# A change to a kernel

A Trainium2 kernel in raw Bass. Each change is traced through the code before it is run; then its result is given, and at the end why.

## The inputs

From the reference program:

~~~python
D_MODEL = 1024
BATCH = 1
SEQ = 256
DEPTH = 2
BLOCK = 128
EPS = 1e-6
NEG = -1e30
MLA_HEADS = 8
MLA_Q_RANK = 256
MLA_KV_RANK = 128
MLA_NOPE = 64
MLA_ROPE = 32
MLA_V = 64
MLA_WIDTH = MLA_HEADS * MLA_V
ROPE_THETA = 10000.0
SWA_HEADS = 8
SWA_KV_HEADS = 2
SWA_GROUP = SWA_HEADS // SWA_KV_HEADS
SWA_HEAD_DIM = 64
SWA_WINDOW = 128
SWA_WIDTH = SWA_HEADS * SWA_HEAD_DIM
SWA_KV_WIDTH = SWA_KV_HEADS * SWA_HEAD_DIM
DIFF_HEADS = 4
DIFF_HEAD_DIM = 64
DIFF_WIDTH = DIFF_HEADS * 2 * DIFF_HEAD_DIM
REL_BUCKETS = 32
REL_MAX_DIST = 128
REL_HEADS = SWA_HEADS + DIFF_HEADS
N_BRANCH = 3
IN_SPLITS = (MLA_Q_RANK, MLA_KV_RANK, MLA_ROPE, MLA_WIDTH,
             SWA_WIDTH, SWA_KV_WIDTH, SWA_KV_WIDTH, SWA_WIDTH,
             DIFF_WIDTH, DIFF_WIDTH, DIFF_WIDTH, DIFF_WIDTH,
             N_BRANCH * D_MODEL)
IN_COLS = sum(IN_SPLITS)
N_EVEN = (DEPTH + 1) // 2
N_ODD = DEPTH // 2
LRU_WIDTH = D_MODEL // 2
LRU_BLOCKS = 8
LRU_BLOCK = LRU_WIDTH // LRU_BLOCKS
TOP_K = 2
def setup_inputs(seed=0):
    out = dict(first_inputs(seed))
    for name, value in second_inputs(seed + 1).items():
        if name != "x":
            out[name + "_2"] = value
    return out
def setup_inputs(seed=0):
    import zlib
    import numpy as np
    out = dict(_drawn_inputs(seed))
    spreads = {}
    factors = {'g_q': 4.65,
     'sink': 8.0,
     'norm_mix_2': 2.936,
     'norm_ffn_2': 2.77,
     'norm_final_2': 8.11,
     'ev_ga_b_2': 8.0,
     'ev_gx_b_2': 8.0,
     'ev_f_b_2': 15.131,
     'od_gate_b_2': 5.156,
     'od_head_norm_2': 4.667}
    for name, (base, spread) in spreads.items():
        noise = np.random.default_rng([zlib.crc32(name.encode()), seed]).standard_normal(out[name].shape)
        drawn = base * np.exp(spread * noise) if base else spread * noise
        out[name] = __import__('jax').numpy.asarray(drawn.astype(out[name].dtype))
    for name, factor in factors.items():
        out[name] = (out[name] * factor).astype(out[name].dtype)
    return out
~~~

## The kernel

This version passes the check below. Parts that the changes do not touch are left out, as marked.

~~~python
from contextlib import ExitStack
import numpy as np
import concourse.bass as bass
from concourse import mybir
F32 = mybir.dt.float32
F32R = mybir.dt.float32r
I32 = mybir.dt.int32
U32 = mybir.dt.uint32
ALU = mybir.AluOpType
ACT = mybir.ActivationFunctionType
AX_X = mybir.AxisListType.X
P = 128
# ... lines 13 to 44 left out
    before = (j < i)
    flip = np.eye(P)[::-1]
# ... lines 47 to 53 left out
        self.known, self.counts = known, {}
    def tick(self, sem, *step, by=1):
        self.counts[sem.name] = self.counts.get(sem.name, 0) + by
        self.counts[(sem.name, *step)] = self.counts[sem.name]
        return by
    def when(self, sem, *step):
        return self.known.get((sem.name, *step), 1)
def two_blocks(nc, A, C, out, known):
    _, S, D = A["x"].shape
    L = A["w_in"].shape[0]
    KD, NT = D // P, S // P
    FF = A["ev_ffn_w1_2"].shape[2]
    NE, _, FE = A["od_exp_w1_2"].shape[1:]
    SLOT, RING = 2176, 6
    ticks = Ticks(known)
    tick, when = ticks.tick, ticks.when
# ... lines 70 to 80 left out
    def sem(name):
        return ctx.enter_context(nc.semaphore(name))
    x = sb("x", KD, S)
    h = sb("h", KD, S)
    BLK = 512
    EHALF, ERING = KD * BLK // 2, 14
    POOL = EHALF * ERING
    pool = ctx.enter_context(nc.sbuf_tensor("pool", [P, POOL], F32))[:, :]
    taken = [0]
    def place(*shape):
        n = int(np.prod(shape))
        t = pool[:, taken[0]:taken[0] + n]
        taken[0] += n
        assert taken[0] <= POOL, taken[0]
        return split(t, *shape)
    expert_ring = pool
# ... lines 97 to 99 left out
    small = sb("small", 512)
    ones_sb = sb("ones", P)
# ... lines 102 to 110 left out
    tmp = sb("tmp", 2, S, within=dense)
    dense.close()
    w_hi = [sb(f"w_hi{i}", EHALF, dt=F32R) for i in range(3)]
    w_lo = [sb(f"w_lo{i}", EHALF, dt=F32R) for i in range(3)]
# ... lines 115 to 124 left out
    before, iota = mean[256], mean[128]
    flat = place(3 * KD * S)
    gates = split(flat, 24, S)
    table_up, lines = split(flat[:, 0:12 * 384], 12, 384), flat[:, 4608:5120]
    flip, onehot_sb, window_sb = flat[:, 5120:5248], flat[0:32, 5248:5760], None
    table = place(12, 384)
# ... lines 131 to 133 left out
    cq = split(cq_flat, 3, S)
# ... lines 135 to 148 left out
    taken[0] = 0
# ... lines 150 to 157 left out
    mixed = place(8, S)
    lru_w = place(2, 4, HEAD)
# ... lines 160 to 166 stand in the diff
    gstate = place(4, S)
    chunkmask, restart = place(P), place(S)
# ... lines 169 to 174 stand in the diff
    bank = [ctx.enter_context(nc.psum_tensor(f"bank{i}", [P, 512], F32))[:, :] for i in range(8)]
    vec_at, rows = {}, []
# ... lines 177 to 182 left out
    NA = rows[-1][3]
# ... lines 184 to 188 left out
    def vec(name, i, n=1):
        a = vec_at[name] + i
        return vecs[:, a:a + n]
    cursor = [0]
    def few(n):
        cursor[0] += n
# ... lines 195 to 201 stand in the diff
    lamv, lamp, lame = split(few(4 * L), 4, L), few(2 * L), few(2 * L)
    nlam, gsub = few(L), few(L)
# ... lines 204 to 213 left out
    loaded_rows, loaded_bias, loaded_tables = sem("loaded_rows"), sem("loaded_bias"), sem("loaded_tables")
# ... lines 215 to 217 left out
    lines_out, table_in = sem("lines_out"), sem("table_in")
    slot_loaded = [sem(f"slot_loaded{i}") for i in range(RING)]
    consts_set, rows_ready = sem("consts_set"), sem("rows_ready")
    psum_ready = sem("psum_ready")
    act_step, dve_step = sem("act_step"), sem("dve_step")
# ... lines 223 to 228 stand in the diff
    scored, exp_ready, prob_ready = sem("scored"), sem("exp_ready"), sem("prob_ready")
# ... lines 230 to 242 left out
    stream = []
    where = {}
    loaded_at = []
    def item(key, src, shape=None, copies=None):
        n = len(stream)
        where[key] = n
        shape = shape or tuple(src.shape[1:])
        assert int(np.prod(shape)) <= SLOT
        at = (n % RING) * SLOT
        tile = split(ring[:, at:at + int(np.prod(shape))], *shape)
        copies = copies(tile) if copies else [(tile, src)]
        stream.append((tile, copies))
        loaded_at.append((loaded_at[n - RING] if n >= RING else 0) + 16 * len(copies))
# ... lines 256 to 264 stand in the diff
                 ("vc1", 3488, 3744), ("zc", 3744, 4000), ("zc1", 4000, 4256)]
        for key, a, b in edges:
            if key == "qb":
                for i in range(2):
                    src = cols("w_in", l, a, b)
# ... lines 270 to 279 left out
            if key == "za1":
# ... lines 281 to 285 left out
                item(("ukv", l), None, (2, 512), lambda tile: [
# ... lines 287 to 292 stand in the diff
                item(("wo" + b, l, i), cols(name, l, 512 * i, 512 * i + 512))
        for i in range(4):
            item(("out", l, i), cols("w_out", l, 256 * i, 256 * i + 256))
    for key, a, b in (("xr", 0, 256), ("xr1", 256, 512), ("yr", 512, 768), ("yr1", 768, 1024), ("qf", 1024, 1280),
                      ("qf1", 1280, 1536), ("kf", 1536, 1792), ("kf1", 1792, 2048), ("vf", 2048, 2304),
                      ("vf1", 2304, 2568)):
        item((key,), cols("ev_w_in_2", 0, a, b))
    for i in range(4):
        item(("evout", i), cols("ev_w_out_2", 0, 256 * i, 256 * i + 256))
    for i in range(FF // 256):
# ... lines 303 to 311 stand in the diff
    item(("router",), cols("od_router_2", 0, 0, NE))
    written, freed_at = {}, {}
    def wrote(*key):
        tick(psum_ready, *key)
        return 1
    def psum(eng, *key):
        eng.wait_ge(psum_ready, when(psum_ready, *key))
        return bank[known.get(("bank", *key), 0)]
    def units(l):
        return [("a", l, i, True) for i in range(8)] + [("b", l, i, True) for i in range(8)] + \
               [("c", l, i, i % 2 == 1) for i in range(8)]
# ... lines 323 to 338 left out
            halves += [(2, blk - 1, 0), (2, blk - 1, 1)]
# ... lines 340 to 345 stand in the diff
            if q == nth[3, n, 1] + 2:
# ... lines 347 to 356 left out
    scratch = nc.dram_tensor("scratch", (12, 512), F32, kind="Internal").ap()
    block = ctx.enter_context(nc.Block())
    @block.tensor
    def _(pe):
# ... lines 361 to 363 left out
        def claim(group, key, freed_by, *step):
            n = order[group][turn[group] % 4]
            turn[group] += 1
            if n in busy:
                pe.wait_ge(busy[n][0], busy[n][1])
            busy[n] = (freed_by, when(freed_by, *step))
            ticks.counts[("bank", *key)] = n
            return bank[n]
        def take(*key):
            n = where[key]
# ... lines 374 to 383 stand in the diff
        def mean_square(key, n, scale, tile=sq, first=0):
            b = claim("gemm", ("ms", *key), rstd_ready, *key)
            for k in range(n):
# ... lines 387 to 396 stand in the diff
                for k in range(K):
                    m = nc.tensor.matmul(b[:, t * width:(t + 1) * width], src[:, k, t * P:t * P + P],
                                         slot[:, k, a:a + width], start=(k == 0), stop=(k == K - 1))
            m.then_inc(psum_ready, wrote(*key))
# ... lines 401 to 414 left out
        nc.tensor.matmul(b[0:12, :], rel_bias_sb, onehot_sb, start=True, stop=True)\
            .then_inc(psum_ready, wrote("lines"))
        pe.wait_ge(consts_set, when(consts_set, "ones"))
        pe.wait_ge(const_ready, when(const_ready, "lamp"))
# ... lines 419 to 430 stand in the diff
            if br == "a":
                pe.wait_ge(rope_ready, when(rope_ready, "k", l))
                pe.wait_ge(rope_ready, when(rope_ready, "q", l, i // 4))
                pe.wait_ge(proj_ready, when(proj_ready, "kn", l, i // 2))
# ... lines 435 to 469 left out
        def values(u):
# ... lines 471 to 488 left out
            m.then_inc(psum_ready, wrote("o", br, l, i))
        def run_units(us, between):
            for n, u in enumerate(us):
                scores(u)
# ... lines 493 to 520 stand in the diff
            chunk(("kr", l), "gemm", proj_ready, ("kr", l), KD, lambda k: w[:, k, P:2 * P], lambda k: h[:, k])
# ... lines 522 to 570 left out
            def gate_share(n):
                if n % 2 == 0:
                    slot[0] = take("gcols", l, n // 2)
                chunk(("gcols", l, n), "gemm", tanh_ready, ("gcols", l, n), KD,
# ... lines 575 to 582 stand in the diff
                nc.tensor.matmul(b[:, 0:S], mean[128], subsq[:, i], start=True, stop=True)\
                    .then_inc(psum_ready, wrote("ms", "sub", l, i))
# ... lines 585 to 598 left out
            for i in range(4):
                w = take("out", l, i)
# ... lines 601 to 618 stand in the diff
                release(name + "1" * j)
        pe.wait_ge(loaded_block2, when(loaded_block2, "all"))
# ... lines 621 to 633 left out
        for i in range(4):
# ... lines 635 to 641 stand in the diff
# ... lines 642 to 644 left out
        def down(w, hd, j, last=False):
# ... lines 646 to 652 left out
        def up(i):
            w1, w3 = take("f1", i), take("f3", i)
            for j in range(2):
# ... lines 656 to 661 stand in the diff
            release("f1", i)
            release("f3", i)
        up(0)
        for i in range(NF):
# ... lines 666 to 668 left out
            for j in range(2):
                pe.wait_ge(hidden_ready, when(hidden_ready, "ffn", i, j))
                m = down(w, hidden[:, (2 * i + j) % 4], j, last=(i == NF - 1 and j == 1))
            m.then_inc(psum_ready, wrote("down", i))
# ... lines 673 to 696 stand in the diff
            for t in range(NT):
                m = nc.tensor.transpose(b[:, P * t:P * t + P], kstate[:, hd, P * t:P * t + P], ident)
            m.then_inc(psum_ready, wrote("kst", hd))
            pe.wait_ge(gla_act, when(gla_act, "kst", hd))
            o2 = [claim("attn", ("go", hd, e), gla_act, "o", hd, e) for e in range(2)]
            for t in range(NT):
                tok = slice(P * t, P * t + P)
# ... lines 704 to 709 stand in the diff
                                     gscore[:, t], start=True, stop=False, skip_group_check=True)
                for q in range(2):
# ... lines 712 to 720 left out
                    if n < CHUNKS - 1:
                        r = slice(64 * q, 64 * q + 64)
                        b = claim("gemm", ("gst", hd, n), gstate_ready, hd, n)
                        nc.tensor.matmul(b[:, 0:S], kstate_t[r, hd, t], gv[r, t, S * hd:S * hd + S],
                                         start=True, stop=True).then_inc(psum_ready, wrote("gst", hd, n))
# ... lines 726 to 728 left out
        for i in range(4):
# ... lines 730 to 740 stand in the diff
        release("router")
        for name, src, ready in (("h", h, None), ("x", x, None)):
# ... lines 743 to 783 left out
        m.then_inc(item_products, tick(item_products, by=max(span(item_products), 1)))
# ... lines 785 to 852 left out
    def _(act):
        def fetch(s, dst, src, **how):
            act.dma_start(dst, src, **how).then_inc(s, tick(s, by=16))
        for dst, ap, n, end in rows:
# ... lines 857 to 870 left out
        for dst, name in ((rot, "rot"), (cos, "cos"), (sin, "sin")):
            fetch(loaded_tables, dst, C[name])
        ticks.counts[("loaded_tables", "all")] = ticks.counts["loaded_tables"]
# ... lines 874 to 883 stand in the diff
        act.wait_ge(loaded_tables, when(loaded_tables, "all"))
        def squares(key, n, src, ready):
            for k in range(n):
                act.wait_ge(*ready(k))
                nc.scalar.activation(sq[:, k], src[:, k], ACT.Square).then_inc(sq_ready, tick(sq_ready, *key, k))
# ... lines 889 to 892 left out
        def copy_out(key, dst, n=S):
            b = psum(act, *key)
            nc.scalar.activation(dst, b[0:dst.shape[0], 0:n], ACT.Copy).then_inc(proj_ready, tick(proj_ready, *key))
        def half_tanh(key, dst):
            b = psum(act, *key)
            nc.scalar.activation(dst, b[:, 0:S], ACT.Tanh, scale=0.5).then_inc(tanh_ready, tick(tanh_ready, *key))
# ... lines 899 to 926 left out
        def run_units(us, between):
            for n, u in enumerate(us):
                exps(u)
                between(n)
# ... lines 931 to 940 stand in the diff
# ... lines 941 to 965 left out
            for j in range(2):
                b = psum(act, "vc", l, j)
                nc.scalar.activation(vc[:, :, 256 * j:256 * j + 256], b.rearrange("p (t n) -> p t n", t=NT), ACT.Copy)\
# ... lines 969 to 975 stand in the diff
                b = psum(act, "out", l, c)
# ... lines 977 to 993 left out
        for name, dst in (("yr", yr), ("qf", qf), ("kf", kf)):
# ... lines 995 to 1031 left out
        act.wait_ge(psum_ready, when(psum_ready, "ms", "mix", 1))
# ... lines 1033 to 1035 left out
        ticks.counts[("loaded_gla", "all")] = ticks.counts["loaded_gla"]
# ... lines 1037 to 1049 stand in the diff
                .then_inc(gla_act, tick(gla_act, "glog", c))
# ... lines 1051 to 1054 left out
        for hd in range(4):
# ... lines 1056 to 1060 left out
            for n in range(CHUNKS):
# ... lines 1062 to 1071 stand in the diff
                    .then_inc(sq_ready, tick(sq_ready, "gla", hd, e))
                nc.scalar.activation(go[:, 2 * hd + e], b[:, 0:S], ACT.Copy).then_inc(gla_act, tick(gla_act, "o", hd, e))
# ... lines 1074 to 1080 left out
        for name, dst in (("h", h_tok), ("x", acc)):
# ... lines 1082 to 1095 left out
        m.then_inc(item_scalar, tick(item_scalar, by=max(span(item_scalar), 1)))
# ... lines 1097 to 1099 left out
        def copy_results(sem, wait, *step):
# ... lines 1101 to 1103 left out
            m.then_inc(sem, tick(sem, *step))
        with act.Fori(0, count) as i:
            for q, (w, blk, half) in enumerate(halves):
# ... lines 1107 to 1113 stand in the diff
                for step, n in after(q):
# ... lines 1115 to 1140 left out
    def _(dve):
        V = nc.vector
        def link(m):
            m.then_inc(dve_step, tick(dve_step))
            dve.wait_ge(dve_step, ticks.counts["dve_step"])
# ... lines 1146 to 1151 left out
        for t in range(NT):
            for g in range(2):
                b = psum(dve, "xT", t, g)
                V.tensor_copy(x[:, 4 * g:4 * g + 4, P * t:P * t + P], b.rearrange("p (c n) -> p c n", n=P))\
# ... lines 1156 to 1161 stand in the diff
            .then_inc(const_ready, tick(const_ready, "lines"))
        for l in range(L):
            for j in range(2):
# ... lines 1165 to 1183 stand in the diff
            V.reciprocal(rstd[:, slot], rstd[:, slot])\
# ... lines 1185 to 1187 left out
        def gate(name, dst, *key):
            dve.wait_ge(tanh_ready, when(tanh_ready, name, *key))
            V.scalar_tensor_tensor(dst, dst, 1.0, bank_of(name, *key)[:, 0:S], ALU.add, ALU.mult)\
                .then_inc(z_ready, tick(z_ready, name, *key))
# ... lines 1192 to 1232 left out
        def output(u):
# ... lines 1234 to 1240 left out
                m = V.tensor_copy(mixed[r, 4 + c], b[r, 0:S])
# ... lines 1242 to 1257 stand in the diff
            r = inverse_root("pre", l)
# ... lines 1259 to 1283 left out
            for c in range(4):
# ... lines 1285 to 1291 stand in the diff
                link(V.scalar_tensor_tensor(o["c"][:, c], o["c"][:, c], gsub[:, l:l + 1], r, ALU.mult, ALU.mult))
                V.scalar_tensor_tensor(o["c"][:, c], o["c"][:, c], 0.5, z["c"][:, c], ALU.mult, ALU.mult)\
                    .then_inc(o_ready, tick(o_ready, "c", l, c))
            for n, br in enumerate("abc"):
                for c in range(KD):
                    b = psum(dve, "wo" + br, l, c)
                    dst = h[:, c] if br == "a" else tmp[:, c % 2]
# ... lines 1299 to 1312 left out
        def normed(key, weights):
            r = inverse_root(*key)
            for k in range(KD):
                V.scalar_tensor_tensor(h[:, k], x[:, k], weights(k), r, ALU.mult, ALU.mult)\
                    .then_inc(h_ready, tick(h_ready, *key, k))
# ... lines 1318 to 1393 left out
        for n in range(2 * NF):
# ... lines 1395 to 1398 left out
            V.tensor_tensor(hidden[:, n % 4], silu[:, n % 4], bank_of("up", i, j)[:, S:2 * S], ALU.mult)\
                .then_inc(hidden_ready, tick(hidden_ready, "ffn", i, j))
        def add_sums(name, *key):
            dve.wait_ge(psum_ready, when(psum_ready, *key))
            for c in range(KD):
                V.tensor_tensor(x[:, c], bank[4 + c // 2][:, S * (c % 2):S * (c % 2) + S], x[:, c], ALU.add)\
# ... lines 1405 to 1412 stand in the diff
        V.tensor_scalar(kintra, kintra, 1.0, None, ALU.add).then_inc(gla_dve, tick(gla_dve, "one"))
# ... lines 1414 to 1417 left out
        for hd in range(4):
# ... lines 1419 to 1421 left out
        for hd in range(4):
# ... lines 1423 to 1427 left out
        for hd in range(4):
            for n in range(CHUNKS):
                if n % 2 == 0:
# ... lines 1431 to 1436 stand in the diff
                if n == 0:
                    m = V.tensor_copy(gstate[:, hd], b[:, 0:S])
                else:
                    dve.wait_ge(gstate_ready, when(gstate_ready, hd, n - 1))
# ... lines 1441 to 1446 stand in the diff
                c = 2 * hd + e
# ... lines 1448 to 1518 left out
        m.then_inc(item_vector, tick(item_vector, by=max(span(item_vector), 1)))
# ... lines 1520 to 1525 left out
            V.tensor_tensor(a, bank[(2, 3, 6, 7)[r]], a, ALU.add).then_inc(sem, tick(sem, "add", r))
# ... lines 1527 to 1533 stand in the diff
# ... lines 1534 to 1572 left out
# ... lines 1573 to 1595 stand in the diff
# ... lines 1596 to 1621 left out
def kernel(**inputs):
# ... lines 1623 to 1627 left out
    for _ in range(3):
        nc = bacc.Bacc("TRN2", target_bir_lowering=False, num_devices=1)
        A = {n: nc.dram_tensor(f"in_{n}", a.shape, mybir.dt.from_np(a.dtype), kind="ExternalInput").ap()
# ... lines 1631 to 1637 left out
~~~

## The check

Each version is built for the chip and then run in the instruction-level simulator with its race detector on. The run must end, and the outputs must be finite and agree with the reference within bounds. A version can fail by a data race, a semaphore race, a deadlock, NaN or inf, wrong values, a read of memory that it has not written, or a refusal by the build. The simulator fills memory that was never written with NaN and refuses most reads of bytes that still belong to an earlier tile.

## Change 1, to the kernel above

~~~diff
--- before.py
+++ after.py
@@ -160,7 +160,6 @@
     taken[0] = 0
     gq, gk, glog = place(4, S), place(4, S), place(4, S)
     gv = place(NT, 1024)
-    gz, go = place(8, S), place(8, S)
     qdec, kintra, kstate = place(4, S), place(4, S), place(4, S)
     kstate_t = place(4, NT, P)
     gscore = place(2, P)
@@ -169,6 +168,11 @@
     w2lr = place(512)
     lr = place(S)
     decay = place(4, 4)
+    ERING_FIRST = 8
+    assert taken[0] <= (ERING_FIRST - 2) * EHALF
+    taken[0] = (ERING_FIRST - 2) * EHALF
+    gz, go = place(8, S), place(8, S)
+    assert taken[0] <= ERING_FIRST * EHALF
     taken[0] = 0
     hidden = place(4, S)
     silu = place(4, S)
@@ -195,7 +199,7 @@
         assert cursor[0] <= 512
         return small[:, cursor[0] - n:cursor[0]]
     c_act, c_t = few(8), few(8)
-    mod, gain, gpost = few(24), few(8), few(8)
+    modsum, mod, gain, gpost = few(24), few(24), few(8), few(8)
     sink = few(L * 8)
     rel_bias_sb = few(12)[0:32, :]
     iota8 = few(8)
@@ -223,6 +227,7 @@
     x_ready, h_ready, sq_ready, rstd_ready = sem("x_ready"), sem("h_ready"), sem("sq_ready"), sem("rstd_ready")
     lame_ready, root_ready = sem("lame_ready"), sem("root_ready")
     vecs_ready, mod_ready, const_ready = sem("vecs_ready"), sem("mod_ready"), sem("const_ready")
+    ada_ready, modsum_ready, table_ready = sem("ada_ready"), sem("modsum_ready"), sem("table_ready")
     proj_ready = sem("proj_ready")
     tanh_ready = sem("tanh_ready")
     z_ready, cn_ready, rope_ready = sem("z_ready"), sem("cn_ready"), sem("rope_ready")
@@ -256,9 +261,12 @@
     def cols(name, l, a, b, k=None):
         w = A[name][l]
         return w.rearrange("(k p) n -> p k n", p=P)[:, :, a:b]
+    ADA_ORDER, ADA_VECTOR = (0, 4, 1, 5, 2, 3), 4
     for l in range(L):
-        for i in range(12):
-            item(("ada", l, i), cols("w_ada", l, 256 * i, 256 * i + 256))
+        if l == 0:
+            for i in ADA_ORDER:
+                for j in (2 * i, 2 * i + 1):
+                    item(("ada", l, j), cols("w_ada", l, 256 * j, 256 * j + 256))
         edges = [("cq", 0, 256), ("ckv", 256, 416), ("za", 416, 672), ("za1", 672, 928), ("qb", 928, 1440),
                  ("kvb", 1440, 1696), ("zb", 1696, 1952), ("zb1", 1952, 2208), ("qc", 2208, 2464),
                  ("qc1", 2464, 2720), ("kc", 2720, 2976), ("kc1", 2976, 3232), ("vc", 3232, 3488),
@@ -287,6 +295,9 @@
                     (tile[:, j].rearrange("p (h d) -> p h d", h=8), ukv[:, :, HEAD * j:HEAD * j + HEAD])
                     for j in range(2)])
         for i in range(12):
+            if i % 2 == 0 and l + 1 < L:
+                for j in (i, i + 1):
+                    item(("ada", l + 1, j), cols("w_ada", l + 1, 256 * j, 256 * j + 256))
             item(("gcols", l, i), cols("w_in", l, 4256 + 256 * i, 4512 + 256 * i))
         for b, name in (("a", "w_o_mla"), ("b", "w_o_swa"), ("c", "w_o_diff")):
             for i in range(2):
@@ -303,9 +314,9 @@
         item(("f1", i), cols("ev_ffn_w1_2", 0, 256 * i, 256 * i + 256))
         item(("f3", i), cols("ev_ffn_w3_2", 0, 256 * i, 256 * i + 256))
         item(("f2", i), A["ev_ffn_w2_2"][0][256 * i:256 * i + 256].rearrange("(k p) n -> p k n", p=P))
-    for key, a, b in (("gq", 0, 256), ("gq1", 256, 512), ("gk", 512, 768), ("gk1", 768, 1024), ("gv", 1024, 1280),
+    for key, a, b in (("gq", 0, 256), ("gq1", 256, 512), ("gk", 512, 768), ("gk1", 768, 1024), ("lr", 3072, 3088), ("gv", 1024, 1280),
                       ("gv1", 1280, 1536), ("gv2", 1536, 1792), ("gv3", 1792, 2048), ("gg", 2048, 2304),
-                      ("gg1", 2304, 2560), ("gg2", 2560, 2816), ("gg3", 2816, 3088)):
+                      ("gg1", 2304, 2560), ("gg2", 2560, 2816), ("gg3", 2816, 3072)):
         item((key,), cols("od_w_in_2", 0, a, b))
     for i in range(4):
         item(("odout", i), cols("od_w_out_2", 0, 256 * i, 256 * i + 256))
@@ -340,6 +351,9 @@
     NH = len(halves)
     assert NH % 3 == 0 and NH % ERING == 0
     nth = {hf: q for q, hf in enumerate(halves)}
+    def ring_slot(q):
+        n = (q + ERING_FIRST) % ERING
+        return expert_ring[:, EHALF * n:EHALF * n + EHALF]
     def after(q):
         steps = []
         for n in range(NBLK):
@@ -374,10 +388,12 @@
             pe.wait_ge(slot_loaded[n % RING], loaded_at[n])
             return stream[n][0]
         def release(*key):
-            freed_at[where[key]] = ticks.counts["psum_ready"]
-        def chunk(key, group, freed_by, step, K, left, right, cols=S, rows=P, base=0):
+            freed_at[where[key]] = (psum_ready, ticks.counts["psum_ready"])
+        def chunk(key, group, freed_by, step, K, left, right, cols=S, rows=P, base=0, fresh=None):
             b = claim(group, key, freed_by, *step)
             for k in range(K):
+                if fresh:
+                    pe.wait_ge(h_ready, when(h_ready, *fresh, k))
                 m = nc.tensor.matmul(b[base:base + rows, 0:cols], left(k), right(k), start=(k == 0), stop=(k == K - 1))
             m.then_inc(psum_ready, wrote(*key))
             return b
@@ -387,10 +403,10 @@
                 pe.wait_ge(sq_ready, when(sq_ready, *key, k))
                 m = nc.tensor.matmul(b[:, 0:S], mean[scale], tile[:, first + k], start=(k == 0), stop=(k == n - 1))
             m.then_inc(psum_ready, wrote("ms", *key))
-        def project(slot, key, n, freed_by, src=h, K=KD, first=0):
+        def project(slot, key, n, freed_by, src=h, K=KD, first=0, fresh=None):
             for m in range(n):
                 chunk((*key, first + m), "gemm", freed_by, (*key, first + m), K,
-                      lambda k: slot[:, k, P * m:P * m + P], lambda k: src[:, k])
+                      lambda k: slot[:, k, P * m:P * m + P], lambda k: src[:, k], fresh=fresh if m == 0 else None)
         def project_tokens(slot, key, width, freed_by, src=h, K=KD, a=0):
             b = claim("gemm", key, freed_by, *key)
             for t in range(NT):
@@ -419,12 +435,6 @@
         b = claim("gemm", ("lams",), lame_ready, "lame")
         nc.tensor.matmul(b[:, 0:2 * L], ones_sb[0:HEAD, 0:P], lamp[0:HEAD, :], start=True, stop=True)\
             .then_inc(psum_ready, wrote("lams"))
-        pe.wait_ge(table_in, when(table_in, "all"))
-        pe.wait_ge(loaded_tables, when(loaded_tables, "all"))
-        for i in range(12):
-            b = claim("gemm", ("table", i), const_ready, "table", i)
-            nc.tensor.matmul(b[:, 0:384], flip, table_up[:, i], start=True, stop=True)\
-                .then_inc(psum_ready, wrote("table", i))
         def scores(u):
             br, l, i, _ = u
             b = claim("attn", ("s", br, l, i), *((exp_ready, "exp", br, l, i) if br == "a" else (scored, br, l, i)))
@@ -493,28 +503,44 @@
                 between(n)
                 if n > 0 and us[n - 1][3]:
                     turn_probs(us[n - 1])
-                    if n > 1:
-                        pass
                     values(us[n - 1])
             turn_probs(us[-1])
             values(us[-1])
         pe.wait_ge(vecs_ready, when(vecs_ready, "c_act"))
+        def modulation(l, i):
+            b = claim("gemm", ("mod", l, i), modsum_ready, l, i)
+            pe.wait_ge(ada_ready, when(ada_ready, l, i))
+            for a in range(2):
+                for j in range(2):
+                    m = nc.tensor.matmul(b[:, 2 * a + j:2 * a + j + 1], tmp[:, a, P * j:P * j + P], ones_sb[:, 0:1],
+                                         start=True, stop=True)
+            m.then_inc(psum_ready, wrote("mod", l, i))
         for l in range(L):
-            b = claim("gemm", ("mod", l), mod_ready, "mod", l)
-            for i in range(12):
-                w = take("ada", l, i)
-                for j in range(2):
-                    for k in range(KD):
-                        m = nc.tensor.matmul(b[:, 2 * i + j:2 * i + j + 1], w[:, k, P * j:P * j + P],
-                                             c_act[:, k:k + 1], start=(k == 0), stop=(k == KD - 1))
-                m.then_inc(psum_ready, wrote("mod", l, i))
-                release("ada", l, i)
-            ticks.counts[("psum_ready", "mod", l)] = ticks.counts["psum_ready"]
+            if l == 0:
+                for i in ADA_ORDER:
+                    if i < ADA_VECTOR:
+                        modulation(l, i)
+                    else:
+                        b = claim("gemm", ("mod", l, i), modsum_ready, l, i)
+                        for a in range(2):
+                            w = take("ada", l, 2 * i + a)
+                            for j in range(2):
+                                for k in range(KD):
+                                    m = nc.tensor.matmul(b[:, 2 * a + j:2 * a + j + 1], w[:, k, P * j:P * j + P],
+                                                         c_act[:, k:k + 1], start=(k == 0), stop=(k == KD - 1))
+                        m.then_inc(psum_ready, wrote("mod", l, i))
+                        for a in range(2):
+                            release("ada", l, 2 * i + a)
             mean_square(("pre", l), KD, 1024)
-            for k in range(KD):
-                pe.wait_ge(h_ready, when(h_ready, "pre", l, k))
+            if l == 0:
+                pe.wait_ge(table_in, when(table_in, "all"))
+                pe.wait_ge(loaded_tables, when(loaded_tables, "all"))
+                for i in range(12):
+                    b = claim("gemm", ("table", i), table_ready, "table", i)
+                    nc.tensor.matmul(b[:, 0:384], flip, table_up[:, i], start=True, stop=True)\
+                        .then_inc(psum_ready, wrote("table", i))
             w = take("cq", l)
-            project(w, ("cq", l), 2, proj_ready)
+            project(w, ("cq", l), 2, proj_ready, fresh=("pre", l))
             release("cq", l)
             w = take("ckv", l)
             project(w, ("ckv", l), 1, proj_ready)
@@ -575,8 +601,12 @@
                       lambda k: slot[0][:, k, P * (n % 2):P * (n % 2) + P], lambda k: h[:, k])
                 if n % 2:
                     release("gcols", l, n // 2)
+                if n % 4 == 1 and n > 4 and l + 1 < L:
+                    modulation(l + 1, n // 4 - 1)
             slot = [None]
             run_units(units(l), gate_share)
+            if l + 1 < L:
+                modulation(l + 1, 5)
             for i in range(4):
                 b = claim("gemm", ("ms", "sub", l, i), rstd_ready, "sub", l, i)
                 pe.wait_ge(sq_ready, when(sq_ready, "sub", l, i, 0))
@@ -601,18 +631,15 @@
                 project(w, ("out", l), 2, yo_ready, first=2 * i)
                 release("out", l, i)
             mean_square(("post", l), KD, 1024)
-        def normed(key):
-            mean_square(key, KD, 1024)
-            for k in range(KD):
-                pe.wait_ge(h_ready, when(h_ready, *key, k))
-        normed(("mix", 0))
+        mean_square(("mix", 0), KD, 1024)
         for name in ("xr", "yr", "qf", "kf", "vf"):
             for j in range(2):
                 w = take(name + "1" * j)
                 if name == "vf":
                     project_tokens(w, ("vf", j), 256, proj_ready)
                 else:
-                    project(w, (name,), 2, proj_ready, first=2 * j)
+                    project(w, (name,), 2, proj_ready, first=2 * j,
+                            fresh=("mix", 0) if (name, j) == ("xr", 0) else None)
                 if name == "vf" and j == 1:
                     chunk(("flog",), "gemm", clog_ready, ("flog",), KD, lambda k: w[:, k, 256:264],
                           lambda k: h[:, k], rows=8)
@@ -635,7 +662,7 @@
             w = take("evout", i)
             project(w, ("evout",), 2, x_ready, first=2 * i, src=mixed)
             release("evout", i)
-        normed(("ffn", 0))
+        mean_square(("ffn", 0), KD, 1024)
         def clear_sums():
             for n in range(4):
                 if 4 + n in busy:
@@ -656,6 +683,8 @@
                 b = claim("gemm", ("up", i, j), hidden_ready, "ffn", i, j)
                 for a, w in enumerate((w1, w3)):
                     for k in range(KD):
+                        if i == j == a == 0:
+                            pe.wait_ge(h_ready, when(h_ready, "ffn", 0, k))
                         m = nc.tensor.matmul(b[:, S * a:S * a + S], w[:, k, P * j:P * j + P], h[:, k],
                                              start=(k == 0), stop=(k == KD - 1))
                 m.then_inc(psum_ready, wrote("up", i, j))
@@ -673,24 +702,34 @@
             release("f2", i)
         for n in range(4):
             busy[4 + n] = (x_ready, when(x_ready, "ffn", 2 * n + 1))
-        normed(("mix", 1))
-        for name, n in (("gq", 2), ("gk", 2), ("gv", 4), ("gg", 4)):
-            for j in range(n):
-                key = name + ["", "1", "2", "3"][j]
-                w = take(key)
-                if name == "gv":
-                    project_tokens(w, ("gv", j), 256, proj_ready)
-                else:
-                    project(w, (name,), 2, z_ready if name == "gg" else proj_ready, first=2 * j)
-                if key == "gg3":
-                    chunk(("lr",), "gemm", proj_ready, ("lr",), KD, lambda k: w[:, k, 256:272], lambda k: h[:, k],
-                          rows=16)
-                release(key)
+        mean_square(("mix", 1), KD, 1024)
+        for name in ("gq", "gk"):
+            for j in range(2):
+                w = take(name + "1" * j)
+                project(w, (name,), 2, proj_ready, first=2 * j, fresh=("mix", 1) if (name, j) == ("gq", 0) else None)
+                release(name + "1" * j)
+        w = take("lr")
+        chunk(("lr",), "gemm", proj_ready, ("lr",), KD, lambda k: w[:, k], lambda k: h[:, k], rows=16)
+        release("lr")
+        w = take("gv")
+        project_tokens(w, ("gv", 0), 256, proj_ready)
+        release("gv")
         pe.wait_ge(proj_ready, when(proj_ready, "lr"))
         pe.wait_ge(loaded_gla, when(loaded_gla, "all"))
         for c in range(4):
             chunk(("glog", c), "gemm", gla_act, ("glog", c), 1, lambda k: w2lr[0:16, P * c:P * c + P],
                   lambda k: lr[0:16, :])
+        for j in range(1, 4):
+            w = take("gv" + str(j))
+            project_tokens(w, ("gv", j), 256, proj_ready)
+            release("gv" + str(j))
+        def output_gate(hd, e):
+            key = "gg" + ["", "1", "2", "3"][hd]
+            w = take(key)
+            chunk(("gg", 2 * hd + e), "gemm", z_ready, ("gg", 2 * hd + e), KD,
+                  lambda k: w[:, k, P * e:P * e + P], lambda k: h[:, k])
+            if e:
+                release(key)
         for hd in range(4):
             pe.wait_ge(gla_dve, when(gla_dve, "kstate", hd))
             b = claim("gemm", ("kst", hd), gla_act, "kst", hd)
@@ -704,6 +743,7 @@
                 b = claim("gemm", ("gs", hd, t), gscore_ready, hd, t)
                 nc.tensor.matmul(b[:, 0:P], kintra[:, hd, tok], qdec[:, hd, tok], start=True, stop=True)\
                     .then_inc(psum_ready, wrote("gs", hd, t))
+                output_gate(hd, t)
                 pe.wait_ge(gscore_ready, when(gscore_ready, hd, t))
                 for e in range(2):
                     nc.tensor.matmul(o2[e][:, tok], gv[:, t, S * hd + P * e:S * hd + P * e + P],
@@ -730,11 +770,13 @@
             w = take("odout", i)
             project(w, ("odout",), 2, x_ready, first=2 * i, src=go)
             release("odout", i)
-        normed(("ffn", 1))
+        mean_square(("ffn", 1), KD, 1024)
         w = take("router")
         b = claim("gemm", ("logits",), route_ready, "logits")
         for t in range(NT):
             for k in range(KD):
+                if t == 0:
+                    pe.wait_ge(h_ready, when(h_ready, "ffn", 1, k))
                 m = nc.tensor.matmul(b[:, 8 * t:8 * t + 8], h[:, k, P * t:P * t + P], w[:, k], start=(k == 0),
                                      stop=(k == KD - 1))
         m.then_inc(psum_ready, wrote("logits"))
@@ -874,10 +916,10 @@
         act.wait_ge(consts_set, when(consts_set, "eps"))
         act.wait_ge(vecs_ready, when(vecs_ready, "all"))
         nc.scalar.activation(c_t, vec("c", 0, 8), ACT.Tanh, scale=0.5).then_inc(act_step, tick(act_step, "c"))
+        act.wait_ge(const_ready, when(const_ready, "lines"))
+        act.dma_start(scratch, lines[0:12, :]).then_inc(lines_out, tick(lines_out, "all", by=16))
         b = psum(act, "lams")
         nc.scalar.activation(lame, b[:, 0:2 * L], ACT.Exp).then_inc(lame_ready, tick(lame_ready, "lame"))
-        act.wait_ge(const_ready, when(const_ready, "lines"))
-        act.dma_start(scratch, lines[0:12, :]).then_inc(lines_out, tick(lines_out, "all", by=16))
         act.wait_ge(lines_out, when(lines_out, "all"))
         shifted = bass.AP(tensor=scratch.tensor, offset=0, ap=[[1, P], [512, 12], [1, 384]])
         act.dma_start(table_up, shifted).then_inc(table_in, tick(table_in, "all", by=16))
@@ -931,10 +973,28 @@
                 if n > 0 and us[n - 1][3]:
                     turned_out(us[n - 1])
             turned_out(us[-1])
+        def modulation(l, i):
+            b = psum(act, "mod", l, i)
+            if l > 0:
+                act.wait_ge(mod_ready, when(mod_ready, "mod", l - 1))
+            nc.scalar.activation(modsum[:, 4 * i:4 * i + 4], b[:, 0:4], ACT.Copy)\
+                .then_inc(modsum_ready, tick(modsum_ready, l, i))
+        def gate_share(l, n):
+            half_tanh(("gcols", l, n), gates[:, n])
+            if n % 4 == 1 and n > 4 and l + 1 < L:
+                modulation(l + 1, n // 4 - 1)
         for l in range(L):
             squares(("pre", l), KD, x, lambda k: (x_ready, when(x_ready, "in", NT - 1, 1) if l == 0 else
                                                   when(x_ready, "l", l - 1, k)))
+            if l == 0:
+                for i in ADA_ORDER:
+                    modulation(l, i)
             root("pre", l)
+            if l == 0:
+                for i in range(12):
+                    b = psum(act, "table", i)
+                    nc.scalar.activation(table[:, i], b[:, 0:384], ACT.Copy)\
+                        .then_inc(table_ready, tick(table_ready, "table", i))
             for c, key in enumerate((("cq", l, 0), ("cq", l, 1), ("ckv", l, 0))):
                 b = psum(act, *key)
                 name = ("q", l, c) if c < 2 else ("kv", l, 0)
@@ -969,7 +1029,9 @@
                     .then_inc(proj_ready, tick(proj_ready, "vc", l, j))
             for c in range(4):
                 half_tanh(("zc", l, c), z["c"][:, c])
-            run_units(units(l), lambda n: half_tanh(("gcols", l, n), gates[:, n]))
+            run_units(units(l), lambda n: gate_share(l, n))
+            if l + 1 < L:
+                modulation(l + 1, 5)
             for c in range(4):
                 root("sub", l, c, slot=c)
             for c in range(KD):
@@ -1037,13 +1099,12 @@
         for name, dst in (("gq", gq), ("gk", gk)):
             for c in range(4):
                 copy_out((name, c), dst[:, c])
-        for j in range(4):
+        copy_out(("lr",), lr[0:16, :])
+        def values_out(j):
             b = psum(act, "gv", j)
             nc.scalar.activation(gv[:, :, 256 * j:256 * j + 256], b.rearrange("p (t n) -> p t n", t=NT), ACT.Copy)\
                 .then_inc(proj_ready, tick(proj_ready, "gv", j))
-        for c in range(KD):
-            half_tanh(("gg", c), gz[:, c])
-        copy_out(("lr",), lr[0:16, :])
+        values_out(0)
         for c in range(4):
             b = psum(act, "glog", c)
             nc.scalar.activation(glog[:, c], b[:, 0:S], ACT.Identity, bias=vec("od_gate_b_2", c))\
@@ -1062,10 +1123,14 @@
                 nc.scalar.activation(kstate[:, hd, 64 * n:64 * n + 64], glog[:, hd, 64 * n:64 * n + 64], ACT.Exp,
                                      scale=-1.0, bias=glog[:, hd, 64 * n + 63:64 * n + 64])\
                     .then_inc(gla_act, tick(gla_act, "es", hd))
+        for j in range(1, 4):
+            values_out(j)
         for hd in range(4):
             b = psum(act, "kst", hd)
             nc.scalar.activation(kstate_t[:, hd].rearrange("p a b -> p (a b)"), b[:, 0:S], ACT.Copy)\
                 .then_inc(gla_act, tick(gla_act, "kst", hd))
+            for e in range(2):
+                half_tanh(("gg", 2 * hd + e), gz[:, 2 * hd + e])
             for e in range(2):
                 b = psum(act, "go", hd, e)
                 nc.scalar.activation(sq[:, 2 * hd + e], b[:, 0:S], ACT.Square)\
@@ -1107,7 +1172,7 @@
                 act.wait_ge(expert_loaded[q % ERING], i * (16 * NH // ERING) + 16 * (q // ERING + 1))
                 act.wait_ge(item_products, at(item_products, i, "half", q - 3) if q >= 3 else
                             at(item_products, i, "half", q - 3 + NH, items=-1))
-                nc.scalar.activation(w_hi[q % 3], expert_ring[:, EHALF * (q % ERING):EHALF * (q % ERING + 1)], ACT.Copy)\
+                nc.scalar.activation(w_hi[q % 3], ring_slot(q), ACT.Copy)\
                     .then_inc(item_scalar, tick(item_scalar, "hi", q))
                 if q == 1:
                     copy_results(item_scalar, (item_products, at(item_products, i, "half", NH - 1, items=-1)), "y")
@@ -1156,6 +1221,34 @@
                     .then_inc(x_ready, tick(x_ready, "in", t, g))
         b = psum(dve, "vecs")
         V.tensor_copy(vecs[:, 0:NA + NB], b[:, 0:NA + NB]).then_inc(vecs_ready, tick(vecs_ready, "all"))
+        dve.wait_ge(act_step, when(act_step, "c"))
+        dve.wait_ge(vecs_ready, when(vecs_ready, "all"))
+        link(V.scalar_tensor_tensor(c_act, c_t, 1.0, vec("c", 0, 8), ALU.add, ALU.mult))
+        V.tensor_scalar(c_act, c_act, 0.5, None, ALU.mult).then_inc(vecs_ready, tick(vecs_ready, "c_act"))
+        def modulation(l, i, ks=range(KD)):
+            if i > 0 and 0 in ks:
+                dve.wait_ge(psum_ready, when(psum_ready, "mod", l, i - 1))
+            ws = []
+            for a in range(2):
+                n = where["ada", l, 2 * i + a]
+                dve.wait_ge(slot_loaded[n % RING], loaded_at[n])
+                ws.append(stream[n][0])
+            for k in ks:
+                for a in range(2):
+                    if k == 0:
+                        m = V.tensor_scalar(tmp[:, a], ws[a][:, k], c_act[:, k:k + 1], None, ALU.mult)
+                    else:
+                        dve.wait_ge(dve_step, when(dve_step, "ada", l, i, k - 1, a))
+                        m = V.scalar_tensor_tensor(tmp[:, a], ws[a][:, k], c_act[:, k:k + 1], tmp[:, a],
+                                                   ALU.mult, ALU.add)
+                    if k < KD - 1:
+                        m.then_inc(dve_step, tick(dve_step, "ada", l, i, k, a))
+                    else:
+                        m.then_inc(ada_ready, tick(ada_ready, l, i))
+            for a in range(2 * (KD - 1 in ks)):
+                freed_at[where["ada", l, 2 * i + a]] = (ada_ready, ticks.counts["ada_ready"])
+        dve.wait_ge(vecs_ready, when(vecs_ready, "c_act"))
+        modulation(0, 0)
         b = psum(dve, "lines")
         dve.wait_ge(loaded_bias, when(loaded_bias, "all"))
         V.tensor_tensor(lines[0:12, :], b[0:12, :], window_sb, ALU.add)\
@@ -1165,19 +1258,12 @@
                 V.tensor_tensor(lamp[0:HEAD, 2 * l + j:2 * l + j + 1], lamv[0:HEAD, 2 * j, l:l + 1],
                                 lamv[0:HEAD, 2 * j + 1, l:l + 1], ALU.mult)\
                     .then_inc(const_ready, tick(const_ready, "lamp"))
-        dve.wait_ge(act_step, when(act_step, "c"))
-        dve.wait_ge(vecs_ready, when(vecs_ready, "all"))
-        link(V.scalar_tensor_tensor(c_act, c_t, 1.0, vec("c", 0, 8), ALU.add, ALU.mult))
-        V.tensor_scalar(c_act, c_act, 0.5, None, ALU.mult).then_inc(vecs_ready, tick(vecs_ready, "c_act"))
         dve.wait_ge(lame_ready, when(lame_ready, "lame"))
         for l in range(L):
             link(V.tensor_tensor(nlam[:, l:l + 1], lame[:, 2 * l + 1:2 * l + 2], lame[:, 2 * l:2 * l + 1], ALU.subtract))
             V.tensor_scalar(nlam[:, l:l + 1], nlam[:, l:l + 1], -lam_init(l), None, ALU.add)
             V.tensor_scalar(gsub[:, l:l + 1], vec("g_sub", l), 1.0 - lam_init(l), None, ALU.mult)\
                 .then_inc(dve_step, tick(dve_step, "lam"))
-        for i in range(12):
-            b = psum(dve, "table", i)
-            V.tensor_copy(table[:, i], b[:, 0:384]).then_inc(const_ready, tick(const_ready, "table", i))
         dve.wait_ge(loaded_tables, when(loaded_tables, "all"))
         def inverse_root(*key, slot=0):
             dve.wait_ge(root_ready, when(root_ready, *key))
@@ -1242,16 +1328,20 @@
             else:
                 m = V.scalar_tensor_tensor(o[br][r, c], b[r, 0:S], 0.5, z[br][r, c], ALU.mult, ALU.mult)
             m.then_inc(o_ready, tick(o_ready, br, l, i))
-        def run_units(us):
+        def run_units(us, between=lambda n: None):
             for n, u in enumerate(us):
                 stats(u)
+                between(n)
                 normalise(u)
                 if n > 0 and us[n - 1][3]:
                     output(us[n - 1])
             output(us[-1])
         for l in range(L):
-            b = psum(dve, "mod", l)
-            V.tensor_tensor(mod, b[:, 0:24], vec("b_ada", 24 * l, 24), ALU.add).then_inc(mod_ready, tick(mod_ready, "mod", l))
+            if l == 0:
+                for i in range(1, ADA_VECTOR):
+                    modulation(l, i)
+            dve.wait_ge(modsum_ready, when(modsum_ready, l, ADA_ORDER[-1] if l == 0 else 5))
+            V.tensor_tensor(mod, modsum, vec("b_ada", 24 * l, 24), ALU.add).then_inc(mod_ready, tick(mod_ready, "mod", l))
             dve.wait_ge(mod_ready, when(mod_ready, "mod", l))
             V.tensor_tensor(gpost, mod[:, 16:24], vec("g_post", 8 * l, 8), ALU.mult)
             link(V.scalar_tensor_tensor(gain, mod[:, 8:16], 1.0, vec("g_pre", 8 * l, 8), ALU.add, ALU.mult))
@@ -1285,7 +1375,7 @@
                 gate("zb", z["b"][:, c], l, c)
             for c in range(4):
                 gate("zc", z["c"][:, c], l, c)
-            run_units(units(l))
+            run_units(units(l), lambda n: modulation(l + 1, n // 4, range(2 * (n % 4), 2 * (n % 4) + 2)) if l + 1 < L else None)
             for c in range(4):
                 r = inverse_root("sub", l, c, slot=c)
                 dve.wait_ge(oc_ready, when(oc_ready, "sq", l, c))
@@ -1405,8 +1495,6 @@
                     .then_inc(x_ready, tick(x_ready, name, c))
         add_sums("ffn", "down", NF - 1)
         normed(("mix", 1), lambda k: vec("norm_mix_2", 8 + k))
-        for c in range(KD):
-            gate("gg", gz[:, c], c)
         dve.wait_ge(gla_act, when(gla_act, "glog", 3))
         V.scalar_tensor_tensor(kintra, glog, -1.0, glog, ALU.mult, ALU.max).then_inc(gla_dve, tick(gla_dve, "abs"))
         dve.wait_ge(gla_act, when(gla_act, "exp"))
@@ -1431,6 +1519,8 @@
                     b = psum(dve, "gs", hd, n // 2)
                     V.tensor_tensor(gscore[:, n // 2], b[:, 0:P], chunkmask, ALU.mult)\
                         .then_inc(gscore_ready, tick(gscore_ready, hd, n // 2))
+                    if n:
+                        gate("gg", gz[:, 2 * hd], 2 * hd)
                 if n == CHUNKS - 1:
                     continue
                 b = psum(dve, "gst", hd, n)
@@ -1441,6 +1531,7 @@
                     m = V.scalar_tensor_tensor(gstate[:, hd], gstate[:, hd], decay[:, hd, n:n + 1], b[:, 0:S],
                                                ALU.mult, ALU.add)
                 m.then_inc(gstate_ready, tick(gstate_ready, hd, n))
+            gate("gg", gz[:, 2 * hd + 1], 2 * hd + 1)
             r = inverse_root("gla", hd, slot=hd)
             dve.wait_ge(gla_act, when(gla_act, "o", hd, 1))
             for e in range(2):
@@ -1527,7 +1618,7 @@
         with dve.Fori(0, count) as i:
             for q, (w, blk, half) in enumerate(halves):
                 dve.wait_ge(item_scalar, at(item_scalar, i, "hi", q))
-                V.tensor_tensor(w_lo[q % 3], expert_ring[:, EHALF * (q % ERING):EHALF * (q % ERING + 1)],
+                V.tensor_tensor(w_lo[q % 3], ring_slot(q),
                                 w_hi[q % 3].bitcast(F32), ALU.subtract).then_inc(item_vector, tick(item_vector, "lo", q))
                 for step, n in after(q):
                     if step == "add":
@@ -1573,23 +1664,30 @@
     def _(sp):
         sp.dma_start(xin, A["x"][0].rearrange("(t p) d -> p t d", p=P)).then_inc(x_in, tick(x_in, "x", by=16))
         sp.dma_start(ident, C["ident"]).then_inc(x_in, tick(x_in, "ident", by=16))
-        for n, (_, copies) in enumerate(stream):
-            if n >= RING:
-                sp.wait_ge(psum_ready, freed_at[n - RING])
-            for tile, src in copies:
-                sp.dma_start(tile, src).then_inc(slot_loaded[n % RING], 16)
-        sp.wait_ge(psum_ready, when(psum_ready, "odout", KD - 1))
         w13 = {w: A[f"od_exp_w{w}_2"].rearrange("l e (a k p) f -> (l e) a p k f", a=2, p=P) for w in (1, 3)}
         w2 = A["od_exp_w2_2"].rearrange("l e (a k p) n -> (l e) a p k n", k=2, p=P)
         def load(e, q):
             w, blk, half = halves[q]
-            dst = expert_ring[:, EHALF * (q % ERING):EHALF * (q % ERING + 1)]
+            dst = ring_slot(q)
             if w == 2:
                 src, dst = w2[e, 2 * blk + half], split(dst, 2, D)
             else:
                 src, dst = w13[w][e, half][:, :, BLK * blk:BLK * blk + BLK], split(dst, 4, BLK)
             sp.dma_start(dst, src).then_inc(expert_loaded[q % ERING], 16)
-        for q in range(ERING):
+        sp.wait_ge(loaded_rows, when(loaded_rows, "all"))
+        for n, (_, copies) in enumerate(stream):
+            if n >= RING:
+                sp.wait_ge(*freed_at[n - RING])
+            for tile, src in copies:
+                sp.dma_start(tile, src).then_inc(slot_loaded[n % RING], 16)
+            if n == where[("gv3",)]:
+                for q in range(ERING - ERING_FIRST):
+                    load(0, q)
+        sp.wait_ge(psum_ready, when(psum_ready, "ms", "gla", 3))
+        for q in range(ERING - ERING_FIRST, ERING - 2):
+            load(0, q)
+        sp.wait_ge(psum_ready, when(psum_ready, "odout", KD - 1))
+        for q in range(ERING - 2, ERING):
             load(0, q)
         sp.wait_ge(route_ready, when(route_ready, "items"))
         count = sp.value_load(item_count[0:1, 0:1].bitcast(I32), min_val=NE, max_val=MAXI)
~~~

### Trace

1. Hunks in order.
- Pool layout: `gz, go` move to offset (ERING_FIRST-2)*EHALF; the other recurrent buffers slide down 4096 words.
- `modsum` (24 words of `small`); three semaphores `ada_ready`, `modsum_ready`, `table_ready`.
- Stream: layer 0 `ada` items in order 0,4,1,5,2,3; layer 1 `ada` items interleaved with `gcols`; `lr` becomes its own item, `gg3` shrinks.
- `ring_slot(q)` = slot (q+8)%14; `freed_at` holds (semaphore, count).
- PE: `fresh` waits on `h_ready`; table matmuls moved; new `modulation`; reordered `lr`, `gv`, `gg`.
- ACT: scratch DMA before `lams`; `modulation`; table copies; later `gv` and `gg` work.
- DVE: `modulation` in `tmp`; table copies removed; `gate("gg")` moved into the head loop.
- SP: wait on `loaded_rows`; expert loads in three early groups.

2. Pool sums. EHALF = 8*512/2 = 2048, POOL = 28672 words. Recurrent buffers: 3072+2048+3072+1024+256+1024+128+256+512+256+16 = 11664, under 12288 = 6*2048. `gz, go` take 12288..16384. Both asserts hold; slots 0-5 hold the low buffers, 6-7 hold `gz, go`, 8-13 nothing of this phase.

3. Early expert loads. q=0..5 give slots 8..13, issued after item `gv3`. Items run gq,gq1,gk,gk1,lr,gv,gv1,gv2,gv3, so `gv3` waited for release of `gk`. The `gk` product follows `h_ready` of ("mix",1), hence DVE's `add_sums("ffn",...)`; earlier phases' data is dead, and `hidden`, `silu` start at offset 0 anyway. The printed later writes of this phase end at 16384. Closed.

4. q=6..11 give slots 0..5 after `("ms","gla",3)`. Are any low buffers still read? That matmul reads `sq`, which ACT squared from `go` head 3, so all PE reads of `gv`, `kstate_t`, `gscore`, `qdec`, `gstate` precede it. DVE's last `chunkmask` use preceded `gscore_ready` (3,1), which PE waited for. What remains (`rstd`, `go`, `gz`) is above or outside; loads after `odout` already coexisted with `sq` and `rstd` before. q=12,13 use slots 6,7 after the last `odout`, the last reader of `go`. NH%14==0 keeps slot and `expert_loaded[q % ERING]` one-to-one, and both readers use `ring_slot(q)`. Closed.

5. Layer 0 `ada`. Ring positions: 0,1 = i0; 2,3 = i4; 4,5 = i1; 6,7 = i5; 8,9 = i2; 10,11 = i3. Position 6 waits DVE `ada_ready` of (0,0); 8 waits PE's release of i4; 10 waits `ada_ready` of (0,1). DVE `modulation(0,1)` first waits `psum_ready` of mod(0,0), which PE issues first. PE then does i4, waits i1, does i5, and so on. `ada_ready` rises by 2 per i, and both `freed_at` and `when` take the count after both. No cycle. `slot_loaded` is only raised again after the reader's release, so no wait meets a foreign increment.

6. `tmp` hazards. k>0 waits `dve_step` of (k-1,a): same-engine read-after-write is covered. k=0 for i>0 waits the PE product that read `tmp`. For (1,0), DVE has waited `modsum_ready`, after all layer 0 products. After the units, `tmp[:, c % 2]` is written for "wo b" after `psum(dve, "wo"...)`, a PE product later than `modulation(l + 1, 5)`. Whether hidden `stats`, `normalise` or `output` touch `tmp` is in left-out lines.

7. Values. Column 2a+j sums `tmp[:, a, P*j:...]` over partitions against ones, giving w^T c for rows 256*(2i+a)+128j; ACT stores it at 4i+2a+j, the old 2*item+j. ACT order equals PE order, so the `modsum_ready` count at i=3 is 6. The overwrite for layer 1 waits `mod_ready` of layer 0. Closed.

8. Layer 1 inside the units: deadlock? DVE n=0..3 runs i=0; at n=4 it waits mod(1,0), after `stats(4)` and before `normalise(4)`. PE issues mod(1,0) in `gate_share(5)`, before `turn_probs(u4)`. It needs `scores(5)`: with claims s3,t2,o2,s4,t3,o3,s5 the bank four back is o2, freed by DVE's output at n=3. The `gcols` bank is freed by ACT work before `exps(5)`. At n=20 the wait needs PE n=21: s18,t17,o17,s19,s20,t19,o19,s21, four back is s19, freed by DVE's `scored` at n=19. `gcols` items: block j is ada,ada,g,g; g of block j+1 replaces ada of block j, freed by DVE at n=4j+3, needed by PE at n=4j+4. After n=23, `modulation(1,5)` needs DVE's `between(23)`. Closed on the printed order; the body of `turn_probs` is left out, but its bank frees come from `turned_out(3)`, ahead of `exps(5)`.

9. Table. ACT now writes it and no reader waits `table_ready`. PE's later gemm claims do: twelve tables fill the four banks, and each next claim waits counts 9..12. Every score product follows those, and its readers wait for it. The matmuls wait `table_in`, and the scratch DMA waits `lines`. The bank copies come after ACT's `root("pre", 0)`, whose mean square PE has already issued. Closed.

10. `gv` after `lr`. The old wait on `proj_ready` "lr" covered all `gv`; now all four follow. PE's reader waits `gla_act` ("kst",hd); ACT issues that copy after `values_out(1..3)`. The Trainium skill's PSUM page makes ScalarE's queue strict FIFO and engine-attached increments fire on completion, so a later ACT completion covers these. The kernel's `nlam` is likewise signalled only by the following `gsub`, though that alone proves nothing here. Closed with a small doubt.

11. `gg` in the heads. Gemm claims per head: kst,gs0,gg0,gst0,gst1,gs1,gg1,gst2,ms. gg1 reuses gg0's bank, freed by DVE's gate at n=2, which follows `gscore` 1 (gs1 is issued before gg1) and ACT's tanh of gg0. The next gs0 reuses gg1's bank, freed after the n loop. ACT's tanh of gg1 precedes the `go` reads, and PE's gg1 needs no `go`. No cycle. DVE then reads `gz` after `inverse_root`, which has a DVE reciprocal between; its waiting lines are left out, but `r` needs that completion too.

12. `fresh` waits. `cq`, `xr`, `gq`, `up(0)` and the logits wait each k in their first pass; later products follow in PE order. Whether `clear_sums` reads `h` is left out. The `small` growth is 24 words of 512. `lr` of shape 8x16 gives 16 output rows, as `copy_out(("lr",), lr[0:16, :])` reads.

13. No fault is met on the printed lines. The riskiest new access is PE's read of gv1..3, closed by `pe.wait_ge(gla_act, when(gla_act, "kst", hd))`; next is `tmp` shared with unit code not visible. The forecast is a pass.

Verdict before the run: it passes the check (chance of passing: 85 in 100).

### Result

The version passed the check.

## Why change 1 passed

A near version failed with a data race:

~~~text
RaceCondition: Single-core race (core 0)
READ(small) without proper synchronization with prior op WRITE(small) which is DVE instruction #12, but this READ is only synchronized with DVE instructions through #11.
Prior Instruction I-6758 : DVE TensorScalarPtr wait:S[dve_step]>=1 out=[dt.float32@small_set:[[512, 128], [1, 8]]] in=[dt.float32@small_set:[[512, 128], [1, 8]], 0.5] op0=AluOpType.mult reverse0=False op1=AluOpType.bypass reverse1=False apply_transpose=False is_tensor_scalar_addr=False is_scalar_tensor_tensor=False is_tensor_tensor_scan=False negate_second_output=False  update:S[vecs_ready]++1
[cut]
~~~

From that version to this one:

~~~diff
--- before.py
+++ after.py
@@ -1248,4 +1248,5 @@
             for a in range(2 * (KD - 1 in ks)):
                 freed_at[where["ada", l, 2 * i + a]] = (ada_ready, ticks.counts["ada_ready"])
+        dve.wait_ge(vecs_ready, when(vecs_ready, "c_act"))
         modulation(0, 0)
         b = psum(dve, "lines")
~~~

The place most easily broken is the new reader of `c_act`. Before the change, on the printed lines, only PE read its finished value, after `pe.wait_ge(vecs_ready, when(vecs_ready, "c_act"))`. Now DVE writes it with `V.tensor_scalar(c_act, c_act, 0.5, ...)`, and `modulation(0, 0)` uses `c_act[:, k:k+1]` as a per-partition scalar on the same engine. At k = 0 the only waits inside `modulation(0, 0)` are on `slot_loaded`, raised by loads, and none covers DVE's own write.

The line that keeps it right is `dve.wait_ge(vecs_ready, when(vecs_ready, "c_act"))` just before the call. The near version lacked it. Its message names the prior write as a DVE multiply by 0.5 over eight columns of `small`, which updates `vecs_ready`; the read was synchronised only through DVE #11, not #12. The reading instruction is cut off; likely it is the first `V.tensor_scalar(tmp[:, a], ...)`.

The deciding rule stands in the message and in the Trainium skill's VectorE page: the drain does not make a same-engine read-after-write safe, and a `[P,1]` scalar operand read by the next op without a semaphore was measured stale. How the near version behaves on a chip was not run.

The trace in hindsight. The forecast was right, but no step decided it on the real risk: none mentions `c_act` or the added wait. Step 6 closes same-engine read-after-write for `tmp` alone, and step 13 ranks gv1..3 as riskiest.

Step 1 is false in "the other recurrent buffers slide down 4096 words": only those placed after `gz, go` move, while `gq`, `gk`, `glog` and `gv` keep their offsets. Step 4 is loose in "`sq`, which ACT squared from `go` head 3": the code squares `b[:, 0:S]`, the PSUM bank keyed `"go"`, not the tile `go`. Its ordering conclusion stands, since that bank holds the PE products. The recounted sums, 11664 and 12288, and the stream positions agree with the printed code.

Steps 6, 8, 11 and 12 rested partly on left-out lines. The pass settles, for the simulator, the doubts over `tmp` in the units, `gv` and `clear_sums`.

To carry over. When work moves from PE to DVE, look for operands that DVE itself has just written, above all `[P,1]` scalars: the old consumer's semaphore wait does not cover the new reader, which needs a wait or an explicit drain on DVE.
